# A change to a kernel

A Trainium2 kernel in raw Bass. Each change is traced through the code before it is run; then its result is given, and at the end why.

## The inputs

From the reference program:

~~~python
D_MODEL = 1024
BATCH = 1
SEQ = 1024
DEPTH = 2
DEC_BATCH = 8
DEC_SEQ = 4
PAST_LEN = 4096
PAGE_SIZE = 128
EPS = 1e-6
POOL_GROUPS = 4
POOL_GC = 64
POOL_W = POOL_GROUPS * POOL_GC
POOL_WINDOWS = (2, 4, 8, 16)
POOL_BUF = 15
MLA_H = 8
Q_LORA = 256
KV_LORA = 128
NOPE = 64
ROPE_DIM = 32
V_DIM = 64
MLA_W = MLA_H * V_DIM
ROPE_BASE = 10000.0
MLA_SCALE = (NOPE + ROPE_DIM) ** -0.5
Q_BLOCK = 128
GLA_H = 4
GLA_DK = 32
GLA_DV = 64
GLA_W = GLA_H * GLA_DV
GATE_RANK = 16
GATE_TAU = 16.0
GLA_CHUNK = 64
IN_WIDTHS = (POOL_W, Q_LORA, KV_LORA, ROPE_DIM, GLA_H * GLA_DK, GLA_H * GLA_DK, GLA_W, GATE_RANK, GLA_W)
IN_SPLITS = tuple(int(s) for s in np.cumsum(IN_WIDTHS)[:-1])
P_IN = sum(IN_WIDTHS)
MIX_W = POOL_W + MLA_W + GLA_W
N_MEM = 256
X_H = 4
X_HD = 128
X_W = X_H * X_HD
N_GROUPS = 4
EXP_PER_GROUP = 8
N_EXPERTS = N_GROUPS * EXP_PER_GROUP
TOP_K = 2
D_EXPERT = 256
MOE_BLOCK = 128
kernel_name = 'hybrid_pool_mla_gla_hiermoe_step'
~~~

The reference program's inputs, by name, type and shape:

~~~text
x_prompt: float32 [1, 1024, 1024]
x_sample: float32 [8, 4, 1024]
mem_prompt: float32 [1, 256, 1024]
cache_ckv: float32 [2, 320, 128, 128]
cache_kpe: float32 [2, 320, 128, 32]
page_table: int32 [8, 32]
state_pool: float32 [2, 8, 15, 256]
state_gla: float32 [2, 8, 4, 32, 64]
cache_mem_k: float32 [2, 8, 256, 4, 128]
cache_mem_v: float32 [2, 8, 256, 4, 128]
g_mix: float32 [2, 1024]
w_in: float32 [2, 1024, 1456]
w_pool: float32 [2, 4, 64, 64]
pool_scale: float32 [2, 256]
g_qn: float32 [2, 256]
w_uq: float32 [2, 256, 768]
g_kvn: float32 [2, 128]
w_uk: float32 [2, 128, 8, 64]
w_uv: float32 [2, 128, 8, 64]
w_gk2: float32 [2, 16, 128]
b_gk: float32 [2, 128]
g_gla: float32 [2, 64]
w_out: float32 [2, 1024, 1024]
g_x: float32 [2, 1024]
g_mem: float32 [2, 1024]
w_xq: float32 [2, 1024, 512]
w_xk: float32 [2, 1024, 512]
w_xv: float32 [2, 1024, 512]
w_xo: float32 [2, 512, 1024]
g_ffn: float32 [2, 1024]
w_rg: float32 [2, 1024, 4]
b_rg: float32 [2, 4]
w_re: float32 [2, 1024, 32]
b_re: float32 [2, 32]
w_eg: float32 [2, 32, 1024, 256]
w_eu: float32 [2, 32, 1024, 256]
w_ed: float32 [2, 32, 256, 1024]
g_final: float32 [1024]
~~~

## The kernel

This version passes the check below. Parts that the changes do not touch are left out, as marked.

~~~python
from contextlib import ExitStack
import numpy as np
import concourse.bass as bass
from concourse import mybir
F32 = mybir.dt.float32
I32 = mybir.dt.int32
U8 = mybir.dt.uint8
ALU = mybir.AluOpType
ACT = mybir.ActivationFunctionType
AX = mybir.AxisListType.X
P = 128
DEPTH, D, SEQ, DB, DT = 2, 1024, 1024, 8, 4
KT = D // P
ND = DB * DT
TOK = SEQ + ND
# ... lines 16 to 18 left out
EPS = 1e-6
H, NOPE, ROPE, VD = 8, 64, 32, 64
QK = NOPE + ROPE
MLA_SCALE = float(QK) ** -0.5
# ... lines 23 to 28 left out
PAST = PAGES * PAGE
KROW = 32
BLK = PAST // P
XH, XHD, NMEM = 4, 128, 256
X_SCALE = float(XHD) ** -0.5
NG, EPG, NE, DE = 4, 8, 32, 256
CAP = 128
OVER = 16
NBLK = NE + OVER
WE = KT * 2 * DE + DE // P * D
NR = NG + NE
# ... lines 40 to 46 stand in the diff
IN_MT, OUT_MT, XK_MT, XQ_MT, XO_MT = 8, 8, 4, 4, 8
RING = 4
RING_USES = IN_MT + OUT_MT + XK_MT + XQ_MT + XO_MT // 2
_c = {}
# ... lines 51 to 57 stand in the diff
_v = {}
_at = 0
for _n, _w in (("g_mix", 8), ("g_x", 8), ("g_ffn", 8), ("g_mem", 8), ("g_qn", 2), ("g_kvn", 1), ("b_gk", 1),
# ... lines 61 to 64 left out
def constants():
    c = np.zeros((P, NCONST), np.float32)
    def put(name, a):
        at, w = _c[name]
        c[:, at:at + w] = np.asarray(a, np.float32).reshape(-1, w) if np.ndim(a) == 2 else a
    i = np.arange(P)
    put("ident", np.eye(P))
    put("ones", 1.0)
    put("causal", np.where(i[None, :] <= i[:, None], 0.0, NEG))
# ... lines 74 to 83 stand in the diff
    put("colbatch", np.broadcast_to(col.reshape(1, -1), (P, DB * ND)))
    w = np.array([[WINDOWS[2 * k + p // 64] for k in range(2)] for p in range(P)], np.float32)
    put("pool_inv", 1.0 / w)
    n = np.arange(1, 17, dtype=np.float32)[None, None, :]
    put("pool_fix", (w[:, :, None] / np.minimum(n, w[:, :, None])).reshape(P, -1))
    put("iota32", np.broadcast_to(np.arange(NE)[None, :] - NE, (P, NE)))
# ... lines 90 to 95 stand in the diff
    ang = (pos[None, :] * inv[:, None].astype(np.float32)).astype(np.float32)
    cos, sin = np.cos(ang), np.sin(ang)
    rope = np.stack([np.concatenate([cos, cos]), np.concatenate([-sin, sin])], 1).astype(np.float32)
    s, t = np.arange(P)[:, None], np.arange(P)[None, :]
    masks = [((s // (2 * z) == t // (2 * z)) & (s % (2 * z) < z) & (t % (2 * z) >= z)) for z in LEVELS]
    return c, rope, np.stack(masks, 1).astype(np.float32)
def build(nc, ins, outs):
    with ExitStack() as ctx:
# ... lines 104 to 106 left out
        def sem(name):
            s = ctx.enter_context(nc.semaphore(name))
            sems.append(s)
            return s
# ... lines 111 to 116 left out
        W = KT * TOK
        pages, page_i, page_f = sb("pages", [P, DB], I32), sb("page_i", [P, DB], I32), sb("page_f", [P, DB])
        nmax = sb("nmax", [P, 2, 2])
# ... lines 120 to 123 left out
        ps = ctx.enter_context(nc.psum_tensor("ps", [P, 8, 512], F32))
        def view(at, *shape):
            n = int(np.prod(shape))
            v = arena[:, at:at + n]
            names = [f"a{k}" for k in range(len(shape))]
            if len(shape) == 1:
                return v
            return v.rearrange(f"p ({' '.join(names)}) -> p {' '.join(names)}",
                               **{n_: s for n_, s in zip(names[1:], shape[1:])})
        MIX, XN, PR, VG = 0, W, 2 * W, 3 * W
        SC = 3 * W + (NT + 1) * 512
        def con(name, rows=P):
            at, w = _c[name]
            return consts[0:rows, at:at + w]
# ... lines 138 to 140 left out
        ident, ones = con("ident"), con("ones")
        mix = view(MIX, KT, TOK)
# ... lines 143 to 153 left out
        dsum = view(MIX + 7 * TOK + 304, 2, 2, DB, POOL_BUF + DT)
        wpool = view(SC, 2, P)
        wgk = view(MIX + 4928, P)
        q_h = view(XN, 2, TOK)
# ... lines 158 to 164 stand in the diff
        qswap = view(S2, TOK)
        pt = view(S2 + TOK, 2, 512)
        w_h = view(S2 + TOK + 1024, 2, 384)
# ... lines 168 to 171 left out
        ckv_new, kr_new, ckv_tok = view(keep, ND), view(keep + 32, ND), view(keep + 64, P)
# ... lines 173 to 185 left out
        g_eb, g_ek = ([view(S2 + at + k, P) for at in (256, 2336)] for k in (0, P))
        g_qe, g_kt, g_ktt = view(S2 + 512, 2, P), view(S2 + 768, 2, P), view(S2 + 1024, 2, P)
        g_o, g_sq, g_tmp = view(S2 + 1280, 2, GW), view(S2 + 1792, GW), view(S2 + 2048, GW)
        g_last, g_ms = view(S2 + 2304, 2, DB), view(S2 + 2320, 2, GH)
# ... lines 190 to 199 stand in the diff
        mem_r, mv = view(SC + 6144, NMEM), view(MIX + 7 * TOK, 2, 512)
        qt, xon = view(XN, 2, XH, P), view(XN + 1024, 2, XH, XHD)
        kd, vd = view(XN + 2048, 2, XH, NMEM), view(XN + 4096, 2, 2, 512)
        d_qm = view(XN + 6144, XH, DB, ND)
# ... lines 204 to 211 left out
        e_all, oh1, oh2, both, r_tmp, rank = (view(R + 324 + 288 * k, NT + 1, NE) for k in range(6))
# ... lines 213 to 236 left out
        act_step, dve_step, pool_step = sem("act_step"), sem("dve_step"), sem("pool_step")
# ... lines 238 to 252 left out
        at_done, at_free, g_spread = sem("at_done"), sem("at_free"), sem("g_spread")
        kt_done, kt_evac, st_done, st_ready = sem("kt_done"), sem("kt_evac"), sem("st_done"), sem("st_ready")
# ... lines 255 to 263 stand in the diff
        mstd_ready, mnorm_ready, mv_done, mv_evac = sem("mstd_ready"), sem("mnorm_ready"), sem("mv_done"), sem("mv_evac")
        qt_ready = sem("qt_ready")
# ... lines 266 to 285 left out
            def mark(self, ins):
                self.n += 1
                return ins.then_inc(self.sem, 1)
            def sync(self):
                self.eng.wait_ge(self.sem, self.n)
# ... lines 291 to 430 left out
        def _(pe):
            pe.wait_ge(setup, 80)
            with pe.Fori(0, DEPTH) as l:
# ... lines 434 to 509 left out
                def proj(q, k, b):
                    bank = 4 + b
# ... lines 512 to 545 left out
                with pe.Fori(0, H // 2) as i:
                    for p in range(2):
# ... lines 548 to 563 left out
                        def values(qb, used):
                            for g, s in enumerate(used):
                                pe.wait_ge(tp_free[s % 2], n9 + s // 2 + 1)
                                for kb in range(4 * g, min(4 * g + 4, qb + 1)):
                                    if qb % 4 == 0 and kb == 0:
                                        pe.wait_ge(y_free, 4 * i + 2 * p + qb // 4 + 1)
                                    mm = pe.matmul(ps[:, 6 + qb // 4, (qb % 4) * P:(qb % 4 + 1) * P], v_h[:, p, kb, :],
                                                   pt[:, s % 2, (kb - 4 * g) * P:(kb - 4 * g + 1) * P],
                                                   start=kb == 0, stop=kb == qb)
                            if qb % 4 == 3:
                                mm.then_inc(y_done, 1)
# ... lines 575 to 594 left out
                pe.sem_inc(at_done, 1)
                pe.sem_inc(o_done, 1)
                def levels(p, first, w, idx):
                    for j, lv in enumerate(idx):
                        pe.wait_ge(at_free, first + j + 1)
# ... lines 600 to 603 left out
                def tile(i, p):
# ... lines 605 to 614 left out
                    pe.transpose(ps[:, 7, 0:P], g_kt[:, p, :], ident).then_inc(kt_done, 1)
# ... lines 616 to 637 left out
                pe.transpose(ps[0:ND, 7, 0:P], g_kt[:, 0, 0:ND], ident).then_inc(kt_done, 1)
# ... lines 639 to 653 left out
                pe.wait_ge(o_norm, NT + 2)
                pe.wait_ge(ot_evac, NT + 2)
                for k in range(2):
# ... lines 657 to 724 stand in the diff
                stage_end(pe, 4)
                linear(1, IN_MT, 2, mix)
# ... lines 727 to 916 left out
        def _(act):
            step = Steps(act, act_step)
            act.wait_ge(setup, 80)
            with act.Fori(0, DEPTH) as l:
# ... lines 921 to 927 left out
                def roots(src, r, width, count, base, ready, done):
                    for c in range(count):
                        act.wait_ge(ready, base + c + 1)
                        act.activation(r[:, c * width:(c + 1) * width], src[:, c, 0:width], ACT.Sqrt,
                                       bias=EPS).then_inc(done, 1)
# ... lines 933 to 947 left out
                act.activation(rstd[:, 1, :].rearrange("p (c n) -> p c n", c=NCH), ps[:, NCH:2 * NCH, 0:CH], ACT.Sqrt,
                               bias=EPS).then_inc(lat_std, 1)
# ... lines 950 to 952 left out
                for t in range(NT + 1):
# ... lines 954 to 959 left out
                    if t == 2:
                        act.wait_ge(z_done, 1)
                        act.wait_ge(kr_ready, 1)
                        act.activation(la.rearrange("p (c n) -> p c n", c=NCH), ps[:, 0:NCH, 0:CH], ACT.Identity,
                                       bias=gain("b_gk")).then_inc(z_evac, 1)
# ... lines 965 to 1016 left out
                act.wait_ge(w_full[0], 16 * (H // 2 + 1))
                act.wait_ge(w_full[1], 16 * (H // 2 + 1))
                act.sem_inc(o_evac, 2)
                act.sem_inc(ot_evac, 1)
                def exps(n, p, w, lv):
# ... lines 1022 to 1026 left out
                    if w == P:
                        step.mark(act.activation(g_ek[p], g_b[:, p, :], ACT.Exp, scale=-1.0, bias=g_b[:, p, P - 1:P]))
                        act.activation(g_last[:, p, 0:1], g_b[:, p, P - 1:P], ACT.Exp).then_inc(g_exp, 1)
                    else:
                        step.mark(act.activation(g_ek[0][:, 0:w], g_ek[0][:, 0:w], ACT.Exp))
                        act.activation(g_last[:, 0, :], g_b[:, 0, 0:ND].rearrange("p (b t) -> p b t", b=DB)[:, :, DT - 1], ACT.Exp).then_inc(g_exp, 1)
                def take_kt(n, p, w):
                    act.wait_ge(kt_done, n)
                    act.activation(g_ktt[0:w, p, :], ps[0:w, 7, 0:P], ACT.Copy).then_inc(kt_evac, 1)
                def take_o(n, p, w):
                    act.wait_ge(o_done, n + 1)
                    act.activation(g_o[0:w, p, :], ps[0:w, 4 + p, 0:GW], ACT.Copy).then_inc(o_evac, 1)
                    act.wait_ge(o_sum, n)
                    act.activation(g_ms[0:w, 1, :], g_ms[0:w, 0, :], ACT.Sqrt, bias=EPS, scale=1.0 / GV).then_inc(o_root, 1)
                def take_ot(n, w, cols):
                    act.wait_ge(ot_done, n)
                    act.activation(mix[:, 6:8, cols], ps[:, 6, 0:2 * w].rearrange("p (k t) -> p k t", k=2), ACT.Copy,
                                   scale=gain("g_gla")).then_inc(ot_evac, 1)
# ... lines 1045 to 1048 left out
                act.activation(g_last[:, 0, 0:1], g_b[:, 0, P - 1:P], ACT.Exp).then_inc(g_exp, 1)
# ... lines 1050 to 1067 left out
                for h in range(GH):
                    rows, cols = slice(GK * h, GK * (h + 1)), slice(GV * h, GV * (h + 1))
                    act.dma_start(outs["gla_p"][bass.ds(l, 1), h].rearrange("a k v -> (a k) v"), state[rows, cols]).then_inc(states_stored, 16)
                    act.dma_start(outs["gla_s"][bass.ds(l, 1), :, h].rearrange("a b k v -> (a k) b v"), d_state[rows, :, cols]).then_inc(states_stored, 16)
                act.wait_ge(states_stored, 16 * (DB + 4 + 2 * GH))
# ... lines 1073 to 1093 stand in the diff
                stage_end(act, 4)
                act.wait_ge(mem_full, 16)
                act.activation(mem_sq, mem, ACT.Square, scale=D ** -0.5).then_inc(msq_ready, 1)
                for k in range(KT):
                    if k == RING:
                        act.wait_ge(mssq_ready, 1)
                        act.activation(mem_r, ps[:, 6, 0:NMEM], ACT.Sqrt, bias=EPS).then_inc(mstd_ready, 1)
# ... lines 1101 to 1103 left out
                for j in range(XK_MT):
                    act.wait_ge(lin_done, IN_MT + OUT_MT + j + 1)
                    act.activation(mk[:, j, :], ps[:, (j % 2) * NCH, 0:NMEM], ACT.Copy).then_inc(lin_evac, 1)
                for t in range(2):
                    act.wait_ge(mv_done, t + 1)
                    act.activation(mv[:, t, :], ps[:, 6 + t, :], ACT.Copy).then_inc(mv_evac, 1)
# ... lines 1110 to 1114 left out
                def x_exps(n, p, w):
                    act.wait_ge(xm_ready, n)
                    for h in range(XH):
                        last = act.activation(px[0:w, p, h, :], ps[0:w, 2 * p + h // 2, (h % 2) * NMEM:(h % 2 + 1) * NMEM], ACT.Exp,
                                              bias=xm[0:w, p, 4 + h:5 + h], scale=X_SCALE, accum_out=xm[0:w, p, 8 + h:9 + h])
                    last.then_inc(xp_ready, 1)
                def keep_pt(n, p):
                    for g in range(2):
                        act.wait_ge(xt_done, 2 * n + g + 1)
                        act.activation(pxt[:, p, g, :], ps[:, 4 + g, :], ACT.Copy).then_inc(xt_evac, 1)
# ... lines 1125 to 1140 left out
                for c, tok in chunks:
                    act.wait_ge(lg_done, c + 1)
                    act.activation(lgt[0:NR, tok], ps[0:NR, c, 0:CH], ACT.Identity, bias=gain("b_r", 0, NR)).then_inc(lg_evac, 1)
                def keep_rows(t):
# ... lines 1145 to 1149 left out
                    act.activation(xr[0:m, t % 4, :].rearrange("p (a n) -> p a n", a=2), ps[0:m, b:b + 2, :], ACT.Copy).then_inc(xr_evac, 1)
# ... lines 1151 to 1153 left out
                act.activation(r_exp, r_exp, ACT.Exp).then_inc(rx_out, 1)
# ... lines 1155 to 1157 left out
                def gate_exp(n):
                    act.wait_ge(gu_done, n + 1)
                    act.activation(h_e, ps[:, 2, 0:DE], ACT.Exp, scale=-1.0).then_inc(ge_ready, 1)
                def keep_h(n, p):
                    act.wait_ge(ht_done, n + 1)
                    act.activation(h_t[:, p].rearrange("p k t -> p (k t)"), ps[:, 6, 0:DE], ACT.Copy).then_inc(ht_evac, 1)
# ... lines 1164 to 1212 left out
        def _(dve):
# ... lines 1214 to 1217 left out
            with dve.Fori(0, DEPTH) as l:
# ... lines 1219 to 1274 left out
                dve.tensor_tensor(kr[64:96, :], kr[64:96, :], kswap[64:96, :], ALU.add).then_inc(kr_ready, 1)
                dve.wait_ge(lat_std, 1)
                step(dve.reciprocal(rstd[:, 0, :], rstd[:, 0, :]))
                dve.reciprocal(rstd[:, 1, :], rstd[:, 1, :]).then_inc(lat_norm, 1)
# ... lines 1279 to 1303 left out
                dve.sem_inc(y_free, 2)
# ... lines 1305 to 1307 left out
                def max_of(qb, item):
# ... lines 1309 to 1311 left out
                    dve.tensor_scalar(nmax[:, qb % 2, 1:2], nmax[:, qb % 2, 0:1], -MLA_SCALE, None, ALU.mult).then_inc(nmax_ready, 1)
                def piece(p, k, b, tp, h):
                    dve.wait_ge(tp_done, tp)
                    if k < 3:
                        tok = (slice(0, 512), slice(512, 1024), slice(SEQ, TOK))[k]
                        src, dst = ps[0:QK, 4 + b, 0:tok.stop - tok.start], q_h[0:QK, p, tok]
                        dve.tensor_copy(dst, src).then_inc(tp_free[b], 1)
                    elif k < 5:
                        tok = (slice(0, 512), slice(512, 1024))[k - 3]
# ... lines 1321 to 1327 stand in the diff
                    src = q_h[64:96, p, SEQ:TOK].rearrange("p (b t) -> p b t", b=DB)
                    for j in range(4):
                        step.mark(dve.tensor_copy(qpe_dec[32 * j:32 * j + 32, :, j, bass.ds(DT * h, DT)], src))
                    step.mark(dve.tensor_copy(qpe_new[64:96, :, bass.ds(DT * h, DT)], src))
# ... lines 1332 to 1380 left out
                def take_levels(n8, p, w, order):
                    for j, lv in enumerate(order):
                        dve.wait_ge(at_done, n8 + j + 1 + 1)
                        src = ps[0:w, j % 4, 0:GH * w].rearrange("p (h t) -> p h t", h=GH)
                        dst = g_att[0:w, p, :, 0:w]
# ... lines 1386 to 1391 left out
                def norm_o(n, p, w, gate):
                    dve.wait_ge(o_evac, n + 2)
                    step(dve.tensor_tensor(g_sq[0:w, :], g_o[0:w, p, :], g_o[0:w, p, :], ALU.mult))
                    dve.tensor_reduce(g_ms[0:w, 0, :], g_sq[0:w, :].rearrange("p (h v) -> p h v", h=GH), AX, ALU.add).then_inc(o_sum, 1)
# ... lines 1396 to 1413 left out
                with dve.Fori(0, NT // 2) as i:
                    for p in range(2):
# ... lines 1416 to 1420 left out
                        for j, lv in enumerate([NL - 1] + list(range(NL - 1))):
                            dve.wait_ge(at_done, taken + j + 1 + 1)
                            dve.sem_inc(turn, 1)
# ... lines 1424 to 1430 left out
                            dve.sem_inc(turn, 1)
# ... lines 1432 to 1437 left out
                        dve.scalar_tensor_tensor(out=state, in0=state, scalar=g_last[:, p, 0:1], in1=g_tmp,
                                                 op0=ALU.mult, op1=ALU.add).then_inc(st_ready, 1)
# ... lines 1440 to 1464 left out
                dve.tensor_tensor(d_kt[0:ND], g_ktt[0:ND, 0, :].unsqueeze(1).broadcast_to([ND, DB, P]),
                                  con("rowbatch", ND).unsqueeze(2).broadcast_to([ND, DB, P]), ALU.mult).then_inc(dkt_ready, 1)
                norm_o(NT + 1, 0, ND, vg[0:ND, NT, GW:512])
                for b in range(DB):
# ... lines 1469 to 1471 left out
                    dve.scalar_tensor_tensor(out=d_state[:, b, :], in0=d_state[:, b, :], scalar=g_last[:, 0, b:b + 1], in1=g_tmp,
                                             op0=ALU.mult, op1=ALU.add).then_inc(st_ready, 1)
# ... lines 1474 to 1533 stand in the diff
                def add_linear(tiles, first, at=0):
                    for j in range(tiles):
                        dve.wait_ge(lin_done, first + j + 1)
                        xs = x[:, at + j, :].rearrange("p (c n) -> p c n", c=NCH)
                        dve.tensor_tensor(xs, xs, ps[:, (j % 2) * NCH:(j % 2 + 1) * NCH, 0:CH], ALU.add).then_inc(lin_evac, 1)
# ... lines 1539 to 1563 left out
                def x_norm(n, p, w):
                    dve.wait_ge(xv_done, n)
                    step.sync()
                    dve.tensor_tensor(xon[0:w, p], ps[0:w, 6, :].rearrange("p (h v) -> p h v", h=XH),
                                      xm[0:w, p, 12:16].unsqueeze(2).broadcast_to([w, XH, XHD]), ALU.mult).then_inc(xon_ready, 1)
                def x_keep(n, w, dst):
                    dve.wait_ge(xot_done, n)
                    dve.tensor_copy(dst, ps[:, 7, 0:XH * w].rearrange("p (h t) -> p h t", h=XH)).then_inc(xot_evac, 1)
# ... lines 1572 to 1618 left out
                    step(dve.tensor_tensor(tmp, onehot, every(con("iota32")[:, 0:n]), ALU.mult))
# ... lines 1620 to 1653 left out
                step.mark(dve.tensor_scalar(base, con("iota32"), float(CAP), float(CAP * NE), ALU.mult, ALU.add))
                step(dve.tensor_tensor(jump, oend, nov, ALU.subtract))
                step(dve.tensor_tensor(jump, jump, con("iota32"), ALU.subtract))
# ... lines 1657 to 1727 left out
        def _(pool):
# ... lines 1729 to 1732 left out
            step(pool.tensor_tensor(page_f[:, :], page_f[:, :], con("pmod").broadcast_to([P, DB]), ALU.add))
# ... lines 1734 to 1736 left out
            pool.dma_start(slots.rearrange("(p n) (f c) -> p (n f) c", p=P, c=512),
                           zeros.unsqueeze(1).broadcast_to([P, NBLK * CAP // P * 2, 512])).then_inc(slots_clear, 16)
            with pool.Fori(0, DEPTH) as l:
# ... lines 1740 to 1746 left out
                def rope_q(p, n):
# ... lines 1748 to 1751 left out
                    pool.tensor_tensor(q_h[64:96, p, :], q_h[64:96, p, :], qswap[64:96, :], ALU.add).then_inc(q_rope, 1)
# ... lines 1753 to 1764 left out
                pool.sem_inc(g_pool, 1)
                scale_mask = con("headmask").unsqueeze(2).broadcast_to([P, GH, P])
                def prepare(n, p, cols):
                    q, k = pr[:, 6, cols], pr[:, 7, cols]
                    pool.tensor_tensor(g_q0[:, p], q.unsqueeze(1).broadcast_to([P, GH, P]), scale_mask, ALU.mult).then_inc(g_spread, 1)
# ... lines 1770 to 1789 left out
                pool.memset(d_state, 0.0).then_inc(ds_clear, 1)
                stage_end(pool, 3)
# ... lines 1792 to 1804 stand in the diff
                stage_end(pool, 5)
                stage_end(pool, 6)
# ... lines 1807 to 1818 left out
                pool.sem_inc(qt_ready, 1)
# ... lines 1820 to 1832 left out
                pool.sem_inc(rows_ready, 1)
# ... lines 1834 to 1848 left out
def layout(i):
# ... lines 1850 to 1881 left out
    def put(name, a):
        at, n = _v[name]
        a = np.broadcast_to(a.reshape(-1, a.shape[-1]), (L, a.shape[-1]))
        v[:, :, at:at + n] = a.reshape(L, n, P).transpose(0, 2, 1)
# ... lines 1886 to 1925 left out
    return tuple(np.ascontiguousarray(a) for a in got)
~~~

## The check

Each version is built for the chip and then run in the instruction-level simulator with its race detector on. The run must end, and the outputs must be finite and agree with the reference within bounds. A version can fail by a data race, a semaphore race, a deadlock, NaN or inf, wrong values, a read of memory that it has not written, or a refusal by the build. The simulator fills memory that was never written with NaN and refuses most reads of bytes that still belong to an earlier tile. The race detector takes semaphore waits and drains, with what follows from them, as order. Queue order serves between TensorE's matmuls and transposes, except in the row-tile case below; on another engine it does not order a compute instruction's write after an earlier compute instruction's read, whatever the distance. It also counts as data races, when nothing orders them, two engines on one PSUM bank and 32-partition quadrant, reads included; two matmuls from different row tiles of one tiling mode into one bank and quadrant; and two Pool instructions in which different Q7 cores both read or both write the same 16 partitions, the cores being counted from each operand's start partition. A wait on an engine's compute instruction covers its earlier compute instructions. Most reads of SBUF or PSUM bytes last written under another tensor's name are refused, padding included.

## Change 1, to the kernel above

~~~diff
--- before.py
+++ after.py
@@ -40,7 +40,7 @@
 NEG = -1e30
 SCRATCH = 6640
 DSPLIT = 5
-NSLOT, NGR = 4, BLK // 4
+NSLOT = 3
 NPHYS = 320
 NXQ = (NT + 1) * P
 LOG_SCALE = float(np.log(GK ** -0.5))
@@ -51,7 +51,7 @@
 _at = 0
 for _n, _w in (("ident", 128), ("ones", 128), ("causal", 128), ("below", 128), ("headmask", GH), ("bdmask", GW),
                ("newmask", DB * ND), ("rowbatch", DB), ("colbatch", DB * ND), ("pool_inv", 2), ("pool_fix", 32),
-               ("iota32", 32), ("steps128", 8), ("pmod", 1), ("over", OVER)):
+               ("iota32", 32), ("steps128", 8), ("pmod", 1), ("over", OVER), ("sel", ND)):
     _c[_n] = (_at, _w)
     _at += _w
 NCONST = _at
@@ -74,10 +74,10 @@
     put("below", (i[:, None] < i[None, :]).astype(np.float32))
     put("headmask", (i[:, None] // GK == np.arange(GH)[None, :]) * np.float32(GK ** -0.5))
     put("bdmask", (i[:, None] // GK == np.arange(GW)[None, :] // GV).astype(np.float32))
-    key = np.arange(P)[:, None, None]
+    key = np.arange(ND)[None, None, :]
     b = np.arange(DB)[None, :, None]
-    t = (np.arange(ND) % DT)[None, None, :]
-    ok = (key // DT == b) & (key % DT <= t) & (key < ND)
+    t = (np.arange(P) % DT)[:, None, None]
+    ok = (key // DT == b) & (key % DT <= t)
     put("newmask", np.where(ok, 0.0, NEG).reshape(P, -1))
     put("rowbatch", (i[:, None] // DT == np.arange(DB)[None, :]).astype(np.float32))
     col = (np.arange(ND)[None, :] // DT == np.arange(DB)[:, None]).astype(np.float32)
@@ -90,6 +90,7 @@
     put("steps128", np.broadcast_to(128.0 * np.arange(1, 9)[None, :], (P, 8)))
     put("pmod", (i % (P // PAGES))[:, None])
     put("over", np.broadcast_to(np.arange(OVER)[None, :], (P, OVER)))
+    put("sel", (i[:, None] % ND == np.arange(ND)[None, :]).astype(np.float32))
     pos = np.concatenate([np.arange(SEQ), PAST + np.arange(ND) % DT]).astype(np.float32)
     half = ROPE // 2
     inv = np.float32(10000.0) ** (-np.arange(half, dtype=np.float32) * np.float32(2.0) / np.float32(ROPE))
@@ -158,7 +159,7 @@
         k_h = view(XN + 2 * TOK, 2, TOK)
         v_h = view(XN + 4 * TOK, 2, NT, P)
         prob = view(XN + 4 * TOK + 2048, 2, SEQ)
-        q_dec = view(SC, DB, 224)
+        q_dec = view(SC, DB, ND)
         qpe_dec = view(SC + 1792, DB, 4, ND)
         qpe_new = view(SC + 2816, DB, ND)
         S2 = SC + 3072
@@ -190,10 +191,16 @@
         d_state, d_qe, d_kt = view(XN + 3584, DB, GW), view(XN + 5632, DB, ND), view(XN + 5888, DB, P)
         ck = [view(XN + j * 5120, BLK, P) for j in range(NSLOT)]
         kr_c = [view(XN + j * 5120 + 4096, BLK, ROPE) for j in range(NSLOT)]
-        ct, k4 = view(S2, 2, 512), view(S2 + 1024, 2, P)
-        pd = view(S2 + 1280, BLK, ND)
-        mx, diag, mb, sm, p_new = (view(S2 + 2304 + 32 * k, ND) for k in range(5))
-        small, d_o, o_lat = nmax[:, 0, :], view(S2 + 2464, P), view(S2 + 2592, H, DB, DT)
+        HB = BLK // 2
+        ct, k4 = view(XN + NSLOT * 5120, 2, HB, P), view(XN + NSLOT * 5120 + 4096, 2, 512)
+        pd, pdt = view(XN + NSLOT * 5120 + 5120, 2 * 512), view(S2, 2, 512)
+        o_part, o_lat = view(S2 + 1024, DB, P), view(S2 + 2048, H, DB, DT)
+        p_new, w_sel = view(S2 + 2304, DB, ND), view(S2 + 2560, DB, ND)
+        ckv_rep, pn_t, pn_w = view(SC + 256, 4, ND), view(SC + 384, 2, ND), view(SC + 448, DB, ND)
+        m_all, l_all, m_neg = (view(SC + 704 + DB * k, DB) for k in range(3))
+        m_new, l_new = view(SC + 728, DB), view(SC + 736, DB)
+        st_t, st_d, st_e = view(SC + 744, 2, 5, ND), view(SC + 1064, 5, ND), view(SC + 1224, 5, ND)
+        st_m, st_r = view(SC + 1384, ND), view(SC + 1416, ND)
         mem, mem_n, mem_sq = view(VG, KT, NMEM), view(VG + 2048, KT, NMEM), view(SC + 4096, KT, NMEM)
         wxv = view(SC, KT, 512)
         xq, mk = view(MIX, XH, TOK), view(MIX + XH * NXQ, XH, NMEM)
@@ -255,9 +262,9 @@
         o_done, o_evac, o_sum, o_root, o_norm = sem("o_done"), sem("o_evac"), sem("o_sum"), sem("o_root"), sem("o_norm")
         ot_done, ot_evac, ds_full = sem("ot_done"), sem("ot_evac"), sem("ds_full")
         ds_clear, dkt_ready = sem("ds_clear"), sem("dkt_ready")
-        tok_done, tok_evac = sem("tok_done"), sem("tok_evac")
-        ct_done, ct_evac, k4_done, k4_evac = sem("ct_done"), sem("ct_evac"), sem("k4_done"), sem("k4_evac")
-        sc_done, shifted, pd_ready = sem("sc_done"), sem("shifted"), sem("pd_ready")
+        turned, k4_done, k4_evac = sem("turned"), sem("k4_done"), sem("k4_evac")
+        turn_free = [sem("turn_free_act"), sem("turn_free_dve")]
+        sc_done, m_ready, pd_ready, pv_done, o_kept = sem("sc_done"), sem("m_ready"), sem("pd_ready"), sem("pv_done"), sem("o_kept")
         tail_pe, tail_dve = sem("tail_pe"), sem("tail_dve")
         ck_full = [sem(f"ck_full{j}") for j in range(NSLOT)]
         mem_full, wxv_full, msq_ready, mssq_ready = sem("mem_full"), sem("wxv_full"), sem("msq_ready"), sem("mssq_ready")
@@ -657,68 +664,109 @@
                     mm = pe.transpose(ps[:, 6, k * ND:(k + 1) * ND], g_o[0:ND, 0, k * P:(k + 1) * P], ident[0:ND, 0:ND])
                 mm.then_inc(ot_done, 1)
                 stage_end(pe, 3)
-                pe.transpose(ps[0:ND, 3, 0:P], ckv_new, ident).then_inc(tok_done, 1)
-                pe.wait_ge(tok_evac, 1)
-                def turn_over(n, g):
+                pe.wait_ge(tail_dve, 1)
+                pe.transpose(ps[:, 3, 0:P], ckv_rep.rearrange("p r k -> p (r k)"), ident).then_inc(tail_pe, 1)
+                for n in range(DB):
+                    out = ps[0:ND, 7, n * ND:(n + 1) * ND]
+                    pe.matmul(out, q_dec[:, n, :], ckv_new, start=True, stop=False)
+                    mm = pe.matmul(out, qpe_new[64:96, n, :], kr_new[64:96, :], start=False, stop=True)
+                mm.then_inc(tail_pe, 1)
+                def ring_turns(u, blocks):
+                    if u >= 2:
+                        pe.wait_ge(turn_free[u % 2], u // 2)
+                    for j, b in enumerate(blocks):
+                        mm = pe.transpose(ps[:, u % 2, j * P:(j + 1) * P], b, ident)
+                    mm.then_inc(turned, 1)
+                def turn_half(n, h, u):
                     s = n % NSLOT
-                    if g == 0:
-                        pe.wait_ge(ck_full[s], 32 * (n // NSLOT + 1))
-                    pe.wait_ge(ct_evac, NGR * n + g + 1)
+                    for g in range(4):
+                        ring_turns(u + g, [ck[s][:, HB * h + 4 * g + j, :] for j in range(4)])
+                    if 2 * n + h >= 1:
+                        pe.wait_ge(k4_evac, 2 * n + h)
+                    for g in range(4):
+                        mm = pe.transpose(ps[:, 2, g * P:(g + 1) * P],
+                                          kr_c[s][:, HB * h + 4 * g:HB * h + 4 * g + 4, :].rearrange("p j r -> p (j r)"), ident)
+                    mm.then_inc(k4_done, 1)
+                def turn_probs(n, u):
+                    pe.wait_ge(pd_ready, n + 2)
+                    for g in range(2):
+                        ring_turns(u + g, [pd[:, (4 * g + j) * P:(4 * g + j + 1) * P] for j in range(4)])
+                def latent_scores(n, h, first):
+                    bank = 4 + 2 * (n % 2) + h
                     for j in range(4):
-                        mm = pe.transpose(ps[:, g % 2, j * P:(j + 1) * P], ck[s][:, 4 * g + j, :], ident)
-                    mm.then_inc(ct_done, 1)
-                    pe.wait_ge(k4_evac, NGR * n + g + 1)
-                    pe.transpose(ps[:, 2, 0:P], kr_c[s][:, 4 * g:4 * g + 4, :].rearrange("p j r -> p (j r)"), ident).then_inc(k4_done, 1)
-                def block_scores(n, g):
-                    out = ps[:, 4 + 2 * (n % 2) + g // 4, (g % 4) * P:(g % 4 + 1) * P]
-                    pe.wait_ge(ct_evac, NGR * n + g + 3)
-                    pe.wait_ge(k4_evac, NGR * n + g + 2)
-                    pe.matmul(out, k4[:, g % 2, :], qpe_dec[:, n, :, :].rearrange("p j q -> p (j q)"), start=True, stop=False)
-                    for j in range(4):
-                        mm = pe.matmul(out, ct[:, g % 2, j * P:(j + 1) * P], q_dec[:, n, 96 - ND * j:224 - ND * j],
-                                       start=False, stop=j == 3)
-                    mm.then_inc(sc_done, 1)
-                def new_scores(n):
-                    if n:
-                        pe.wait_ge(tail_dve, 5 * n)
-                    pe.matmul(ps[0:ND, 3, 0:ND], ckv_new, q_dec[:, n, 96:128], start=True, stop=False)
-                    pe.matmul(ps[0:ND, 3, 0:ND], kr_new[64:96, :], qpe_new[64:96, n, :], start=False, stop=True).then_inc(tail_pe, 1)
-                def max_rows(n):
-                    pe.wait_ge(tail_dve, 5 * n + 1)
-                    pe.transpose(ps[0:ND, 3, 0:P], mx, ident).then_inc(tail_pe, 1)
-                def max_everywhere(n):
-                    pe.wait_ge(tail_dve, 5 * n + 2)
-                    pe.matmul(ps[:, 3, 0:ND], ones[0:ND, :], diag[0:ND, :], start=True, stop=True).then_inc(tail_pe, 1)
-                def latents(n):
-                    pe.wait_ge(tail_dve, 5 * n + 3)
-                    for j in range(BLK):
-                        pe.matmul(ps[0:ND, 3, 0:P], pd[:, j, :], ck[n % NSLOT][:, j, :], start=j == 0, stop=False)
-                    pe.matmul(ps[0:ND, 3, 0:P], p_new[0:ND, :], ckv_tok[0:ND, :], start=False, stop=True)
-                    pe.matmul(ps[0:ND, 3, P:P + 1], sm, ones[:, 0:1], start=True, stop=True).then_inc(tail_pe, 1)
-                def latents_back(n):
-                    pe.wait_ge(tail_dve, 5 * n + 4)
-                    pe.transpose(ps[:, 3, 0:ND], d_o[0:ND, :], ident[0:ND, 0:ND]).then_inc(tail_pe, 1)
+                        mm = pe.matmul(ps[ND * j:ND * (j + 1), bank, :].rearrange("p (g k) -> p g k", g=4), q_dec[:, n, :],
+                                       ct[:, h].rearrange("p (g j) k -> p g j k", j=4)[:, :, j, :],
+                                       start=first, stop=not first, skip_group_check=True)
+                    return mm
+                def rope_scores(n, h, first):
+                    return pe.matmul(ps[:, 4 + 2 * (n % 2) + h, :], qpe_dec[:, n, :, :].rearrange("p j q -> p (j q)"), k4[:, h, :],
+                                     start=first, stop=not first, skip_group_check=True)
+                def half_ready(n, h, u):
+                    pe.wait_ge(turn_free[0], (u + 4) // 2)
+                    pe.wait_ge(turn_free[1], (u + 4) // 2)
+                    pe.wait_ge(k4_evac, 2 * n + h + 1)
+                def values(n, u):
+                    pe.wait_ge(turn_free[0], (u + 2) // 2)
+                    pe.wait_ge(turn_free[1], (u + 2) // 2)
+                    if n >= 1:
+                        pe.wait_ge(o_kept, n)
+                    for g in range(8):
+                        for j in range(4):
+                            mm = pe.matmul(ps[ND * j:ND * (j + 1), 3, 0:P],
+                                           pdt[:, g // 4, (g % 4) * P + ND * j:(g % 4) * P + ND * (j + 1)],
+                                           ck[n % NSLOT][:, 4 * g + j, :], start=g == 0, stop=g == 7, skip_group_check=True)
+                    mm.then_inc(pv_done, 1)
+                u = 0
                 for n in range(DB):
-                    turn_over(n, 0)
-                    for g in range(NGR):
-                        if g + 1 < NGR:
-                            turn_over(n, g + 1)
-                        block_scores(n, g)
-                        if n >= 1:
-                            if g == 0:
-                                max_rows(n - 1)
-                            if g == 1:
-                                max_everywhere(n - 1)
-                            if g == 3:
-                                latents(n - 1)
-                            if g == 5:
-                                latents_back(n - 1)
-                    new_scores(n)
-                for f in (max_rows, max_everywhere, latents, latents_back):
-                    f(DB - 1)
-                pe.wait_ge(tail_dve, 5 * DB)
+                    pe.wait_ge(ck_full[n % NSLOT], 32 * (n // NSLOT + 1))
+                    u0 = u
+                    turn_half(n, 0, u0)
+                    u = u0 + 4
+                    if n >= 1:
+                        up = u
+                        turn_probs(n - 1, up)
+                        u += 2
+                    u1 = u
+                    turn_half(n, 1, u1)
+                    u = u1 + 4
+                    half_ready(n, 0, u0)
+                    rope_scores(n, 0, True)
+                    latent_scores(n, 0, False)
+                    if n == 1:
+                        pe.wait_ge(tail_dve, 3)
+                    if n >= 1:
+                        values(n - 1, up)
+                    half_ready(n, 1, u1)
+                    latent_scores(n, 1, True)
+                    rope_scores(n, 1, False).then_inc(sc_done, 1)
+                pe.wait_ge(pd_ready, DB + 1)
+                pe.wait_ge(tail_dve, 4)
+                pe.wait_ge(k4_evac, 2 * DB)
+                pe.transpose(ps[0:DB, 2, 0:P], m_all, ident)
+                pe.transpose(ps[0:DB, 2, P:P + ND], m_new[0:ND, :], ident[0:ND, 0:ND])
+                pe.transpose(ps[0:DB, 2, 160:160 + P], l_all, ident)
+                pe.transpose(ps[0:DB, 2, 160 + P:320], l_new[0:ND, :], ident[0:ND, 0:ND]).then_inc(tail_pe, 1)
+                turn_probs(DB - 1, u)
+                values(DB - 1, u)
+                pe.wait_ge(tail_dve, 6)
+                pe.transpose(ps[:, 2, 0:DB], st_e[0:DB, 0:4, :].rearrange("p j q -> p (j q)"), ident[0:DB, 0:DB])
+                pe.transpose(ps[0:ND, 2, DB:2 * DB], st_e[0:DB, 4, :], ident[0:DB, 0:DB]).then_inc(tail_pe, 1)
+                pe.wait_ge(tail_dve, 7)
+                for g in range(2):
+                    mm = pe.transpose(ps[:, 2, 64 + g * ND:64 + (g + 1) * ND], pn_w[0:ND, 4 * g:4 * g + 4, :].rearrange("p b k -> p (b k)"),
+                                      ident[0:ND, 0:ND])
+                mm.then_inc(tail_pe, 1)
+                pe.wait_ge(tail_dve, 8)
+                pe.wait_ge(o_kept, DB)
+                for n in range(DB):
+                    r = slice(ND * (n % 4), ND * (n % 4) + ND)
+                    out = ps[:, 4 + n % 4, (n // 4) * ND:(n // 4 + 1) * ND]
+                    pe.matmul(out, o_part[:, n, :], w_sel[:, n, :], start=True, stop=False)
+                    mm = pe.matmul(out, ckv_tok[r, :], pn_t[r, n // 4, :], start=False, stop=True)
+                mm.then_inc(tail_pe, 1)
+                pe.wait_ge(tail_dve, 10)
                 for h in range(H):
-                    mm = pe.matmul(ps[64 * (h % 2):64 * (h % 2) + 64, 0, (h // 2) * ND:(h // 2 + 1) * ND],
+                    mm = pe.matmul(ps[64 * (h % 2):64 * (h % 2) + 64, 5, (h // 2) * ND:(h // 2 + 1) * ND],
                                    wuv[:, h * VD:(h + 1) * VD], o_lat[:, h].rearrange("p b t -> p (b t)"),
                                    start=True, stop=True, skip_group_check=True)
                 mm.then_inc(tail_pe, 1)
@@ -1073,21 +1121,34 @@
                 step.sync()
                 step.restart()
                 stage_end(act, 3)
-                act.sem_inc(ct_evac, 2)
-                for n in range(DB + 1):
-                    for g in range(NGR if n < DB else 0):
-                        act.wait_ge(ct_done, NGR * n + g + 1)
-                        act.activation(ct[:, g % 2, :], ps[:, g % 2, :], ACT.Copy).then_inc(ct_evac, 1)
-                        if n >= 1 and g == 3:
-                            act.wait_ge(shifted, n)
-                            step.mark(act.activation(pd, pd, ACT.Exp, scale=MLA_SCALE))
-                            act.activation(p_new[0:ND, :], p_new[0:ND, :], ACT.Exp, scale=MLA_SCALE).then_inc(pd_ready, 1)
-                    if n == DB:
-                        act.wait_ge(shifted, n)
-                        step.mark(act.activation(pd, pd, ACT.Exp, scale=MLA_SCALE))
-                        act.activation(p_new[0:ND, :], p_new[0:ND, :], ACT.Exp, scale=MLA_SCALE).then_inc(pd_ready, 1)
-                act.wait_ge(tail_pe, 5 * DB + 1)
-                act.activation(mix[:, 2:6, SEQ:TOK], ps[:, 0, 0:4 * ND].rearrange("p (k t) -> p k t", k=4), ACT.Copy).then_inc(act_step, 1)
+                def take_turn(u, dst):
+                    act.wait_ge(turned, u + 1)
+                    act.activation(dst, ps[:, 0, :], ACT.Copy).then_inc(turn_free[0], 1)
+                def probs(n):
+                    act.wait_ge(m_ready, n + 1)
+                    act.activation(pd, ps[:, 4 + 2 * (n % 2):6 + 2 * (n % 2), :].rearrange("p a n -> p (a n)"), ACT.Exp,
+                                   bias=m_neg[:, n:n + 1], scale=MLA_SCALE, accum_out=l_all[:, n:n + 1]).then_inc(pd_ready, 1)
+                act.wait_ge(tail_dve, 3)
+                act.activation(p_new[0:ND], p_new[0:ND], ACT.Exp, scale=MLA_SCALE).then_inc(pd_ready, 1)
+                u = 0
+                for n in range(DB):
+                    for h in range(2):
+                        take_turn(u, ct[:, h, 0:4, :].rearrange("p b k -> p (b k)"))
+                        if h == 0 and n >= 1:
+                            probs(n - 1)
+                        take_turn(u + 2, ct[:, h, 8:12, :].rearrange("p b k -> p (b k)"))
+                        u += 4
+                        if h == 0 and n >= 1:
+                            take_turn(u, pdt[:, 0, :])
+                            u += 2
+                    act.wait_ge(k4_done, 2 * n + 2)
+                    act.activation(k4[:, 1, :], ps[:, 2, :], ACT.Copy).then_inc(k4_evac, 1)
+                probs(DB - 1)
+                take_turn(u, pdt[:, 0, :])
+                act.wait_ge(tail_dve, 5)
+                act.activation(st_e[0:DB], st_d[0:DB], ACT.Exp, scale=MLA_SCALE).then_inc(pd_ready, 1)
+                act.wait_ge(tail_pe, 7)
+                act.activation(mix[:, 2:6, SEQ:TOK], ps[:, 5, 0:4 * ND].rearrange("p (k t) -> p k t", k=4), ACT.Copy).then_inc(act_step, 1)
                 step.n += 1
                 step.sync()
                 step.restart()
@@ -1321,7 +1382,7 @@
                         dve.tensor_copy(k_h[0:NOPE, p, tok], ps[0:NOPE, 4 + b, :]).then_inc(tp_free[b], 1)
                     else:
                         dve.wait_ge(zeroed, 1)
-                        dve.tensor_copy(q_dec[:, :, bass.ds(96 + DT * h, DT)],
+                        dve.tensor_copy(q_dec[:, :, bass.ds(DT * h, DT)],
                                         ps[:, 4 + b, 0:ND].rearrange("p (b t) -> p b t", b=DB)).then_inc(tp_free[b], 1)
                 def q_pe(p, n, h):
                     dve.wait_ge(q_rope, n)
@@ -1474,60 +1535,71 @@
                 step.sync()
                 step.restart()
                 stage_end(dve, 3)
-                dve.sem_inc(k4_evac, 1)
-                dve.wait_ge(tok_done, 1)
-                dve.tensor_copy(ckv_tok[0:ND, :], ps[0:ND, 3, 0:P]).then_inc(tok_evac, 1)
-                def take_k4(n, g):
-                    dve.wait_ge(k4_done, NGR * n + g + 1)
-                    dve.tensor_copy(k4[:, g % 2, :], ps[:, 2, 0:P]).then_inc(k4_evac, 1)
-                def blocks_of(n):
-                    return ps[:, 4 + 2 * (n % 2):6 + 2 * (n % 2), :].rearrange("p a n -> p (a n)").rearrange("p (j q) -> p q j", q=ND)
+                dve.tensor_copy(ckv_rep, ckv_new.unsqueeze(1).broadcast_to([P, 4, ND])).then_inc(tail_dve, 1)
+                dve.wait_ge(tail_pe, 1)
+                dve.tensor_copy(ckv_tok, ps[:, 3, 0:P]).then_inc(tail_dve, 1)
+                dve.wait_ge(tail_pe, 2)
+                step(dve.tensor_tensor(p_new[0:ND], ps[0:ND, 7, 0:DB * ND].rearrange("p (b k) -> p b k", b=DB),
+                                       con("newmask", ND).rearrange("p (b k) -> p b k", b=DB), ALU.add))
+                step(dve.tensor_reduce(m_new[0:ND, :], p_new[0:ND], AX, ALU.max))
+                dve.tensor_tensor(p_new[0:ND], p_new[0:ND], m_new[0:ND, :].unsqueeze(2).broadcast_to([ND, DB, ND]),
+                                  ALU.subtract).then_inc(tail_dve, 1)
+                def take_turn(u, dst):
+                    dve.wait_ge(turned, u + 1)
+                    dve.tensor_copy(dst, ps[:, 1, :]).then_inc(turn_free[1], 1)
                 def maxima(n):
-                    dve.wait_ge(sc_done, NGR * (n + 1))
-                    dve.wait_ge(tail_pe, 5 * n + 1)
-                    step.mark(dve.tensor_tensor(p_new[0:ND, :], ps[0:ND, 3, 0:ND],
-                                                con("newmask", ND).rearrange("p (b q) -> p b q", b=DB)[:, n, :], ALU.add))
-                    step(dve.tensor_reduce(mx, blocks_of(n), AX, ALU.max))
-                    dve.tensor_tensor(mx[0:ND, :], mx[0:ND, :], p_new[0:ND, :], ALU.max).then_inc(tail_dve, 1)
-                def diagonal(n):
-                    dve.wait_ge(tail_pe, 5 * n + 2)
-                    step(dve.reduce_max(small[0:ND, 0:1], ps[0:ND, 3, 0:P], AX))
-                    dve.tensor_scalar(diag[0:ND, :], ident[0:ND, 0:ND], small[0:ND, 0:1], None, ALU.mult).then_inc(tail_dve, 1)
-                def shift(n):
-                    dve.wait_ge(tail_pe, 5 * n + 3)
-                    step(dve.tensor_copy(mb, ps[:, 3, 0:ND]))
-                    step.mark(dve.tensor_tensor(p_new[0:ND, :], p_new[0:ND, :], mb[0:ND, :], ALU.subtract))
-                    dve.tensor_tensor(pd.rearrange("p j q -> p q j"), blocks_of(n), mb.unsqueeze(2).broadcast_to([P, ND, BLK]),
-                                      ALU.subtract).then_inc(shifted, 1)
-                def sums(n):
-                    dve.wait_ge(pd_ready, n + 1)
-                    step(dve.tensor_reduce(sm, pd.rearrange("p j q -> p q j"), AX, ALU.add))
-                    dve.tensor_tensor(sm[0:ND, :], sm[0:ND, :], p_new[0:ND, :], ALU.add).then_inc(tail_dve, 1)
-                def normalise(n):
-                    dve.wait_ge(tail_pe, 5 * n + 4)
-                    step(dve.reciprocal(small[0:ND, 1:2], ps[0:ND, 3, P:P + 1]))
-                    dve.tensor_scalar(d_o[0:ND, :], ps[0:ND, 3, 0:P], small[0:ND, 1:2], None, ALU.mult).then_inc(tail_dve, 1)
-                def keep_latent(n):
-                    dve.wait_ge(tail_pe, 5 * n + 5)
-                    dve.tensor_copy(o_lat[:, :, n, :], ps[:, 3, 0:ND].rearrange("p (h t) -> p h t", h=H)).then_inc(tail_dve, 1)
-                    dve.wait_ge(tail_dve, 5 * n + 5)
+                    dve.wait_ge(sc_done, n + 1)
+                    step(dve.reduce_max(m_all[:, n:n + 1], ps[:, 4 + 2 * (n % 2):6 + 2 * (n % 2), :].rearrange("p a n -> p (a n)"), AX))
+                    dve.tensor_scalar(m_neg[:, n:n + 1], m_all[:, n:n + 1], -MLA_SCALE, None, ALU.mult).then_inc(m_ready, 1)
+                def keep_o(n):
+                    dve.wait_ge(pv_done, n + 1)
+                    dve.tensor_copy(o_part[:, n, :], ps[:, 3, 0:P]).then_inc(o_kept, 1)
+                u = 0
                 for n in range(DB):
-                    for g in range(NGR):
-                        take_k4(n, g)
-                        if n >= 1:
-                            if g == 1:
-                                diagonal(n - 1)
-                            if g == 2:
-                                shift(n - 1)
-                            if g == 3:
-                                sums(n - 1)
-                            if g == 5:
-                                normalise(n - 1)
-                            if g == 6:
-                                keep_latent(n - 1)
-                    maxima(n)
-                for f in (diagonal, shift, sums, normalise, keep_latent):
-                    f(DB - 1)
+                    if n >= 1:
+                        maxima(n - 1)
+                    for h in range(2):
+                        take_turn(u + 1, ct[:, h, 4:8, :].rearrange("p b k -> p (b k)"))
+                        take_turn(u + 3, ct[:, h, 12:16, :].rearrange("p b k -> p (b k)"))
+                        u += 4
+                        if h == 0:
+                            dve.wait_ge(k4_done, 2 * n + 1)
+                            dve.tensor_copy(k4[:, 0, :], ps[:, 2, :]).then_inc(k4_evac, 1)
+                            if n >= 1:
+                                take_turn(u + 1, pdt[:, 1, :])
+                                u += 2
+                    if n >= 1:
+                        keep_o(n - 1)
+                dve.wait_ge(pd_ready, 1)
+                step.mark(dve.tensor_reduce(l_new[0:ND, :], p_new[0:ND], AX, ALU.add))
+                maxima(DB - 1)
+                step.sync()
+                dve.sem_inc(tail_dve, 1)
+                dve.wait_ge(tail_pe, 3)
+                step(dve.tensor_copy(st_t[0:DB].rearrange("p a j q -> p (a j q)"), ps[0:DB, 2, 0:320]))
+                step(dve.tensor_reduce(st_m[0:DB, :], st_t[0:DB, 0].rearrange("p j q -> p q j"), AX, ALU.max))
+                dve.tensor_tensor(st_d[0:DB], st_t[0:DB, 0], st_m[0:DB, :].unsqueeze(1).broadcast_to([DB, 5, ND]),
+                                  ALU.subtract).then_inc(tail_dve, 1)
+                take_turn(u + 1, pdt[:, 1, :])
+                dve.wait_ge(pd_ready, DB + 2)
+                step(dve.tensor_tensor(st_d[0:DB], st_e[0:DB], st_t[0:DB, 1], ALU.mult))
+                step(dve.tensor_reduce(st_r[0:DB, :], st_d[0:DB].rearrange("p j q -> p q j"), AX, ALU.add))
+                step(dve.reciprocal(st_r[0:DB, :], st_r[0:DB, :]))
+                dve.tensor_tensor(st_e[0:DB], st_e[0:DB], st_r[0:DB, :].unsqueeze(1).broadcast_to([DB, 5, ND]),
+                                  ALU.mult).then_inc(tail_dve, 1)
+                keep_o(DB - 1)
+                dve.wait_ge(tail_pe, 4)
+                step.mark(dve.tensor_tensor(w_sel, con("sel").unsqueeze(1).broadcast_to([P, DB, ND]),
+                                            ps[:, 2, 0:DB].unsqueeze(2).broadcast_to([P, DB, ND]), ALU.mult))
+                dve.tensor_tensor(pn_w[0:ND], p_new[0:ND], ps[0:ND, 2, DB:2 * DB].unsqueeze(2).broadcast_to([ND, DB, ND]),
+                                  ALU.mult).then_inc(tail_dve, 1)
+                dve.wait_ge(tail_pe, 5)
+                step.sync()
+                dve.tensor_copy(pn_t, ps[:, 2, 64:64 + 2 * ND].rearrange("p (g q) -> p g q", g=2)).then_inc(tail_dve, 1)
+                dve.wait_ge(tail_pe, 6)
+                dve.tensor_copy(o_lat[:, :, 0:4, :], ps[:, 4:8, 0:ND].rearrange("p b (h t) -> p h b t", h=H)).then_inc(tail_dve, 1)
+                dve.tensor_copy(o_lat[:, :, 4:8, :], ps[:, 4:8, ND:2 * ND].rearrange("p b (h t) -> p h b t", h=H)).then_inc(tail_dve, 1)
+                dve.wait_ge(tail_dve, 10)
                 step.sync()
                 step.restart()
                 stage_end(dve, 4)
@@ -1792,13 +1864,13 @@
                 step(pool.tensor_copy(page_i[:, :], page_f[:, :]))
                 for n in range(DB):
                     if n >= NSLOT:
-                        pool.wait_ge(tail_pe, 5 * (n - NSLOT) + 4)
+                        pool.wait_ge(pv_done, n - NSLOT + 1)
                     for dst, cache in ((ck[n % NSLOT], "cache_ckv"), (kr_c[n % NSLOT], "cache_kpe")):
                         pool.indirect_dma_start(dst.rearrange("p j c -> p (j c)"), None,
                                                 ins[cache].rearrange("l n (q k) c -> (l n q) (k c)", k=KROW),
                                                 bass.IndirectOffsetOnAxis(ap=page_i[:, n:n + 1], axis=0)).then_inc(ck_full[n % NSLOT], 16)
                 for j in range(NSLOT):
-                    pool.wait_ge(ck_full[j], 32 * (DB // NSLOT))
+                    pool.wait_ge(ck_full[j], 32 * ((DB - 1 - j) // NSLOT + 1))
                 step(pool.tensor_scalar(page_f[:, :], page_f[:, :], float(NPHYS * PAGE // KROW), None, ALU.add))
                 step.restart()
                 stage_end(pool, 4)
~~~

### Trace

1. Hunks in order.
- `NSLOT` goes from 4 to 3 and `NGR` is removed.
- A new constant `sel` (32 wide) is added; `newmask` is transposed to query rows by key columns.
- `q_dec` shrinks to `[DB, ND]` at SC.
- New views: `ct`, `k4`, `pd` at XN+15360 onward; `pdt`, `o_part`, `o_lat`, `p_new`, `w_sel` at S2; small statistics at SC+256..1448.
- New semaphores: `turned`, `turn_free[0..1]`, `m_ready`, `pv_done`, `o_kept`.
- PE: new-key scores in bank 7, a transpose ring in banks 0/1, `k4` in bank 2, scores in banks 4-7, values in bank 3, tail in banks 2, 4-7, 5.
- ACT: `take_turn` (bank 0), `probs`, the `k4[:, 1]` copy, two further exps.
- DVE: the `q_dec` column offset, `take_turn` (bank 1), `maxima`, `keep_o`, tail.
- Pool: slot reuse waits on `pv_done`; new final `ck_full` counts.

2. Space. `arena` holds XN from W to 2W, with W = 8·1056 = 8448. The old four slots covered XN+0..20480. Now `ct` takes 15360..19456, `k4` 19456..20480, and `pd` 20480..21504. VG = 3W lies at XN+16896. With `vg[:, NT, GW:512]` and `(NT + 1) * 512`, and NT = 8 for 1024 tokens, VG runs to XN+21504 = SC. So `pd` ends exactly at SC and misses `q_dec`. The S2 views end at S2+2816, below the old 2848. `keep` is defined in lines left out. The SC views end at 1448, below `qpe_dec` at 1792. Every view is a slice of one tensor, `arena`.

3. Row tiles in the first score block. For each n, bank 7 quadrant 0 receives `pe.matmul(out, q_dec[:, n, :], ckv_new, start=True, stop=False)` with 128 rows from partition 0. It then receives `qpe_new[64:96, n, :], kr_new[64:96, :]` with 32 rows from partition 64. Those two are different tiling modes. All eight small matmuls use the same row tile, 64. Each `start=True` clears the bank's bits only after the previous group has finished. No pair from different row tiles of one mode arises.

4. Ring counts. `u` advances by 8 for n=0 and by 10 for each later n, so it reaches 78, and the tail uses turns 78 and 79. ACT takes the even turns and DVE the odd ones. Turn u waits `turn_free[u % 2] >= u // 2`, which is the copy of turn u-2: for turn 2 that is count 1, the copy of turn 0. `half_ready(0, 0, 0)` waits 2 on both semaphores, covering turns 0-3. For n=1, u0=8, up=12 and u1=14. `values(0, 12)` waits 7 on both, covering turns 12 and 13. ACT's order for n=1 is turns 8, probs(0), 10, 12, 14, 16, and DVE's is 9, 11, k4, 13, 15, 17, which matches PE's order.

5. Is `ct[:, 0]` or `pdt` overwritten while PE still reads it? ACT's copy of turn 8 waits `turned >= 9`. That is a PE instruction issued after all scores of n=0, and a wait on an engine's compute instruction covers its earlier compute instructions. `pdt` for batch n is written after a turn that follows `values(n - 1)`. Both are ordered.

6. `pd` reuse. `probs(1)` waits `m_ready >= 2`, which follows `sc_done >= 2`, and that increment comes after `turn_probs(0)` on PE. `pd_ready` counts 1 for `p_new`, n+2 for `probs(n)`, and 10 for `st_e`. The waits `n + 2`, `DB + 1` and `DB + 2` agree with those counts.

7. Score banks. Scores of n=2 reuse banks 4/5 after `turn_probs(1)` has waited `pd_ready >= 3`, so `probs(0)` and `maxima(0)` are done. Bank 7 is first reused at n=1, h=1, behind `pe.wait_ge(tail_dve, 3)`. `maxima` precedes `probs` through `m_ready`, so two engines never read a bank together. For accumulation, the Trainium skill's "PSUM — Partial Sum Buffer" says a first matmul clears bits per bank and per quadrant written. For h=1, four `start=True` matmuls each clear their own quadrant, and the rope matmul adds. For h=0 the rope matmul clears all four quadrants first. `values` keeps one group per quadrant. These sums come out right.

8. Bank 2 and `k4_evac`. `turn_half(n, h)` waits `2n + h` before writing. DVE supplies increments 1, 3, and so on; ACT supplies 2, 4, and so on. ACT's increment needs `k4_done >= 2n + 2`, which PE gives only after waiting `2n + 1`. DVE's next increment needs `k4_done >= 2n + 3`, which comes after PE's wait for `2n + 2`. The increments are chained, so each wait has one source.

9. Deadlock at the n=0/1 seam? ACT's `k4[:, 1]` copy comes after turns 4 and 6, and PE issues the k4 transposes it waits for without waiting for that copy. `probs(0)` needs `maxima(0)`, DVE's first act at n=1, which needs only `sc_done >= 1`. `keep_o(0)` follows turn 17, while PE issues `values(0)` after turn 17 without waiting on `o_kept`. No cycle forms.

10. Pool. Slot 0 serves n = 0, 3, 6, slot 1 serves 1, 4, 7, and slot 2 serves 2, 5. The final waits are 96, 96 and 64, as the formula gives. The refill for n=3 waits `pv_done >= 1`, the end of `values(0)`, the last reader of slot 0.

11. Tail counts. `tail_pe` runs 1 (ckv transpose), 2, 3 (statistics), 4, 5, 6, 7, and `tail_dve` runs 1 to 10. Is `dve.sem_inc(tail_dve, 1)` ordered against increment 3 and against the `m_all` and `l_new` writes? `step.sync()` covers the marked `l_new` reduce and `reduce_max`, and `dve.wait_ge(pd_ready, 1)` follows ACT's wait on count 3. The writes to bank 2 follow counts 4, 6 and 7, each after DVE's previous read. The `w_sel` read precedes increment 7 on the same engine, so it is covered.

12. The final combination.
`r = slice(ND * (n % 4), ND * (n % 4) + ND)`
`out = ps[:, 4 + n % 4, (n // 4) * ND:(n // 4 + 1) * ND]`
The 32-row matmul uses row tile 0 into bank 4 for n=0, row tile 32 into bank 5, 64 into bank 6, and 96 into bank 7. For n=4 it uses row tile 0 into bank 4 again, and for n=7 row tile 96 into bank 7. Could two row tiles share a bank? Bank and row tile both follow `n % 4`, so they cannot. The Trainium skill's "TensorE: Matmul & The Clock Gate" allows tile positions 0/32/64/96 matching the operands' start partitions, and `ckv_tok[r]` and `pn_t[r]` start together. The small transposes into bank 2 all start at partition 0. The last matmuls into bank 5 wait `tail_dve >= 10`.

13. Values. Score row 32j+q, column (g, k) holds block 16h+4g+j. In `ct[:, h]` block `4g + j` is selected by `[:, :, j, :]`. The rope side pairs the `(j r)` partitions of `k4` with `qpe_dec[32j:32j+32, :, j]`. In `values`, g in 0..7 maps to block `4 * g + j`, which agrees. Fully masked batches in `p_new` give `m_new` = -1e30; their `st_e` weight is 0 and `l_new` stays finite at 32. The own batch always has its key t visible. `sel` sums the four quadrants with their weights. The first writes of the rest of `q_dec` and the `zeroed` memset lie in lines left out. With 8 heads of 4 columns, all 32 columns are written anyway.

14. Operands. Each DVE instruction has at most one PSUM input, and paired SBUF inputs start at partition 0. Semaphores go from 11 to 10 in the replaced lines. `ps[:, 4:8, 0:ND]` steps 512 elements between banks inside a partition. Whether `accum_out` starts from zero, the Trainium skill does not say. Here `l_all` is read only after `pd_ready >= 9`.

15. Weighing. No step found a certain fault. The riskiest new access is the row-tiled matmul in step 12, closed by `out = ps[:, 4 + n % 4, ...]`. Next is the reuse of bank 7, closed by `pe.wait_ge(tail_dve, 3)`. The remaining risk lies in the accumulator output, the strided matmul operands and the unprinted layout. The forecast is a pass.

Verdict before the run: it passes the check (chance of passing: 66 in 100).

### Result

The version passed the check. It also gave the right result on a Trainium2 chip.

## Why change 1 passed

A near version failed with a data race:

~~~text
PsumBankConflict: PSUM bank conflict (core 0): DVE READ(ps) and the earlier PE WRITE(ps) both use PSUM bank 3, partitions 0-31, and nothing orders them: the earlier instruction is PE instruction #1313 and engine DVE is only synchronized with PE instructions through #1304.
Prior Instruction I-1679 :  PE Matmult out=[dt.float32@ps_set+1792:[[4096, 32], [1, 32]]] in=[dt.float32@arena_set+36384:[[36592, 128], [1, 32]], dt.float32@arena_set+30080:[[36592, 128], [1, 32]]] start_tensor_calc=True stop_tensor_calc=False tile_size=(128, 32) tile_position=(0, 0) 
[cut]
~~~

From that version to this one (the hunks that bear on the fault; 4 others are left out):

~~~diff
--- before.py
+++ after.py
@@ -668,5 +668,5 @@
                 pe.transpose(ps[:, 3, 0:P], ckv_rep.rearrange("p r k -> p (r k)"), ident).then_inc(tail_pe, 1)
                 for n in range(DB):
-                    out = ps[0:ND, 3, P + n * ND:P + (n + 1) * ND]
+                    out = ps[0:ND, 7, n * ND:(n + 1) * ND]
                     pe.matmul(out, q_dec[:, n, :], ckv_new, start=True, stop=False)
                     mm = pe.matmul(out, qpe_new[64:96, n, :], kr_new[64:96, :], start=False, stop=True)
@@ -1540,5 +1540,5 @@
                 dve.tensor_copy(ckv_tok, ps[:, 3, 0:P]).then_inc(tail_dve, 1)
                 dve.wait_ge(tail_pe, 2)
-                step(dve.tensor_tensor(p_new[0:ND], ps[0:ND, 3, P:P + DB * ND].rearrange("p (b k) -> p b k", b=DB),
+                step(dve.tensor_tensor(p_new[0:ND], ps[0:ND, 7, 0:DB * ND].rearrange("p (b k) -> p b k", b=DB),
                                        con("newmask", ND).rearrange("p (b k) -> p b k", b=DB), ALU.add))
                 step(dve.tensor_reduce(m_new[0:ND, :], p_new[0:ND], AX, ALU.max))
~~~

The most exposed place is bank 3. The change drops `pe.wait_ge(tok_evac, 1)`, so the new-key matmuls follow the `ckv_rep` transpose with no wait, while DVE runs `dve.tensor_copy(ckv_tok, ps[:, 3, 0:P])` behind `tail_pe >= 1` only. The line `out = ps[0:ND, 7, n * ND:(n + 1) * ND]` keeps them out of that bank. Bank 3 is next written by `values(0)`, behind `pe.wait_ge(tail_dve, 3)`, and the copy raises count 2. The same wait guards the reuse of bank 7.

The near version wrote to `ps[0:ND, 3, P + n * ND:P + (n + 1) * ND]`. The message's `ps_set+1792` is 3·512 + 256, which is n = 4 with `start=True`. Its operand `arena_set+30080` is SC + 128, or `q_dec[:, 4, :]`. At two matmuls per n, #1313 lies nine after #1304, which fits the transpose. The reader is cut from the message; it is likely the `ckv_tok` copy of columns 0 to 127.

The columns are disjoint, and that does not help. The rule is in the message and in the Trainium skill's "PSUM — Partial Sum Buffer": two engines on one bank and quadrant collide whatever the address. The near version on the chip: not run.

The trace in hindsight. The forecast was right. Step 7 closed the reuse of bank 7, but no step traced bank 3 or listed the dropped `tok_evac` wait, which is the risk the near run shows.

Step 13 is false: "Fully masked batches" do not exist, since key 4b is visible to every row, and `l_new` lies between 1 and 4, not "at 32". Step 14 is false: "from 11 to 10" is 9 to 10.

Step 11 omitted `pe.wait_ge(k4_evac, 2 * DB)`, which covers ACT's last read of bank 2. Steps 2 and 13 rested on left-out lines (`NT`, `keep`, `zeroed`); offset 30080 confirms NT = 8. The chip result settles the accumulator, strided-operand and layout doubts for these inputs.

To carry over. When a change removes the wait between a PE write to PSUM and the next PE instructions, list the banks those instructions write and check that no other engine may still be reading the same bank and quadrant. Disjoint columns of one bank give no protection.
